# A change to a kernel

A Trainium2 kernel in Tile for eight cores. Each change is traced through the code before it is run; then its result is given, and at the end why.

## The reference

~~~python
import jax, jax.numpy as jnp
from jax import lax
import numpy as np
D_MODEL = 1024
BATCH = 1
SEQ = 512
DEPTH = 1
MEM_LEN = 256
CONV_WIDTH = 512
CONV_K = 3
HG_HEADS = 4
HG_F = 128
HG_I = 128
HG_QK = HG_HEADS * HG_F
HG_WIDTH = HG_HEADS * HG_I
HG_CHUNK = 32
MEM_HEADS = 4
MEM_HEAD_DIM = 128
MEM_WIDTH = MEM_HEADS * MEM_HEAD_DIM
N_BRANCH = 3
BRANCH_WIDTH = 512
D_FF = 4 * D_MODEL
ALPHA = (2.0 * DEPTH) ** 0.25
BETA = (8.0 * DEPTH) ** -0.25
LN_EPS = 1e-5
RMS_EPS = 1e-6
IN_SPLITS = (CONV_WIDTH, CONV_WIDTH, CONV_WIDTH, HG_QK, HG_QK, HG_WIDTH, HG_WIDTH, MEM_WIDTH, D_MODEL, D_MODEL, D_MODEL)
IN_COLS = sum(IN_SPLITS)
kernel_name = "hybrid_conv_hgrn2_memattn_postnorm"
def _layer_norm(x, g, b):
    xf = x.astype(jnp.float32)
    mu = jnp.mean(xf, axis=-1, keepdims=True)
    var = jnp.mean(jnp.square(xf - mu), axis=-1, keepdims=True)
    y = (xf - mu) * lax.rsqrt(var + LN_EPS) * g.astype(jnp.float32) + b.astype(jnp.float32)
    return y.astype(x.dtype)
def _short_conv_mixer(gate_b, gate_c, h, conv_w):
    u = gate_c * h
    seq = u.shape[1]
    u_pad = jnp.pad(u, ((0, 0), (CONV_K - 1, 0), (0, 0)))
    y = u_pad[:, 0:seq] * conv_w[0]
    for tap in range(1, CONV_K):
        y = y + u_pad[:, tap:tap + seq] * conv_w[tap]
    return gate_b * y
def _hgrn2_mixer(q, f_logit, i, g, lb, norm_w):
    bsz, seq, _ = q.shape
    n_chunk = seq // HG_CHUNK
    f32 = jnp.float32
    fl = f_logit.astype(f32)
    lb = lb.astype(f32)
    sig = jax.nn.sigmoid(fl)
    log_f = jnp.log(lb + (1.0 - lb) * sig)
    k = (1.0 - lb) * jax.nn.sigmoid(-fl)
    def to_chunks(t, d):
        return t.reshape(bsz, n_chunk, HG_CHUNK, HG_HEADS, d).transpose(0, 3, 1, 2, 4)
    qc = to_chunks(jax.nn.silu(q.astype(f32)), HG_F)
    kc = to_chunks(k, HG_F)
    vc = to_chunks(i.astype(f32), HG_I)
    bc = jnp.cumsum(to_chunks(log_f, HG_F), axis=3)
    b_ref = bc[:, :, :, HG_CHUNK // 2 - 1:HG_CHUNK // 2, :]
    b_last = bc[:, :, :, -1:, :]
    causal = jnp.tril(jnp.ones((HG_CHUNK, HG_CHUNK), dtype=bool))
    scores = jnp.einsum('bhntf,bhnsf->bhnts', qc * jnp.exp(bc - b_ref), kc * jnp.exp(b_ref - bc))
    scores = jnp.where(causal, scores, 0.0)
    o_intra = jnp.einsum('bhnts,bhnsv->bhntv', scores, vc)
    q_in = qc * jnp.exp(bc)
    k_out = kc * jnp.exp(b_last - bc)
    decay = jnp.exp(b_last[:, :, :, 0, :])
    def step(state, xs):
        q_n, k_n, v_n, dec_n = xs
        o_n = jnp.einsum('bhtf,bhfv->bhtv', q_n, state)
        state = dec_n[..., None] * state + jnp.einsum('bhsf,bhsv->bhfv', k_n, v_n)
        return state, o_n
    xs = (jnp.moveaxis(q_in, 2, 0), jnp.moveaxis(k_out, 2, 0), jnp.moveaxis(vc, 2, 0), jnp.moveaxis(decay, 2, 0))
    init = jnp.zeros((bsz, HG_HEADS, HG_F, HG_I), f32)
    _, o_inter = lax.scan(step, init, xs)
    o = o_intra + jnp.moveaxis(o_inter, 0, 2)
    o = o.transpose(0, 2, 3, 1, 4).reshape(bsz, seq, HG_HEADS, HG_I)
    o = o * lax.rsqrt(jnp.mean(o * o, axis=-1, keepdims=True) + RMS_EPS) * norm_w.astype(f32)
    o = o.reshape(bsz, seq, HG_WIDTH) * jax.nn.silu(g.astype(f32))
    return o.astype(q.dtype)
def _memory_attention(q, mem_k, mem_v):
    bsz, seq, _ = q.shape
    qh = q.reshape(bsz, seq, MEM_HEADS, MEM_HEAD_DIM)
    kh = mem_k.reshape(bsz, MEM_LEN, MEM_HEADS, MEM_HEAD_DIM)
    vh = mem_v.reshape(bsz, MEM_LEN, MEM_HEADS, MEM_HEAD_DIM)
    s = jnp.einsum('bthd,bmhd->bhtm', qh, kh).astype(jnp.float32) * (MEM_HEAD_DIM ** -0.5)
    p = jax.nn.softmax(s, axis=-1).astype(vh.dtype)
    o = jnp.einsum('bhtm,bmhd->bthd', p, vh)
    return o.reshape(bsz, seq, MEM_WIDTH)
def _hybrid_layer(x, mem, lb, w_in, conv_w, hg_norm_w, w_mem_k, w_mem_v, w_branch, b_gate, w_o,
                  ln1_g, ln1_b, w_up, w_down, ln2_g, ln2_b):
    bsz, seq, _ = x.shape
    proj = jnp.einsum('bsd,dc->bsc', x, w_in)
    split_idx = [int(v) for v in np.cumsum(IN_SPLITS)[:-1]]
    cb, cc, ch, hq, hf, hi, hg, mq, ga, gb, gc = jnp.split(proj, split_idx, axis=-1)
    y_a = _short_conv_mixer(cb, cc, ch, conv_w)
    y_b = _hgrn2_mixer(hq, hf, hi, hg, lb, hg_norm_w)
    y_c = _memory_attention(mq, jnp.einsum('bmd,dw->bmw', mem, w_mem_k), jnp.einsum('bmd,dw->bmw', mem, w_mem_v))
    b_ga, b_gb, b_gc = jnp.split(b_gate, N_BRANCH, axis=-1)
    merged = (jax.nn.sigmoid(ga + b_ga) * jnp.einsum('bsw,wd->bsd', y_a, w_branch[0])
              + jax.nn.sigmoid(gb + b_gb) * jnp.einsum('bsw,wd->bsd', y_b, w_branch[1])
              + jax.nn.sigmoid(gc + b_gc) * jnp.einsum('bsw,wd->bsd', y_c, w_branch[2]))
    mixed = jnp.einsum('bsd,de->bse', merged, w_o)
    x = _layer_norm(ALPHA * x + mixed, ln1_g, ln1_b)
    h = jnp.square(jax.nn.relu(jnp.einsum('bsd,df->bsf', x, w_up)))
    x = _layer_norm(ALPHA * x + jnp.einsum('bsf,fd->bsd', h, w_down), ln2_g, ln2_b)
    return x
def setup_float32(seed: int = 0) -> dict:
    key = jax.random.key(0)
    ks = jax.random.split(key, 20)
    nrm = jax.random.normal
    f32 = jnp.float32
    return {
        'x': nrm(ks[0], (BATCH, SEQ, D_MODEL), f32),
        'mem': nrm(ks[1], (BATCH, MEM_LEN, D_MODEL), f32),
        'lower_bounds': 0.02 * nrm(ks[2], (DEPTH, HG_QK), f32),
        'w_in': nrm(ks[3], (DEPTH, D_MODEL, IN_COLS), f32) * D_MODEL ** -0.5,
        'conv_w': nrm(ks[4], (DEPTH, CONV_K, CONV_WIDTH), f32) * CONV_K ** -0.5,
        'hg_norm_w': 1.0 + 0.02 * nrm(ks[5], (DEPTH, HG_I), f32),
        'w_mem_k': nrm(ks[6], (DEPTH, D_MODEL, MEM_WIDTH), f32) * D_MODEL ** -0.5,
        'w_mem_v': nrm(ks[7], (DEPTH, D_MODEL, MEM_WIDTH), f32) * (D_MODEL ** -0.5 * BETA),
        'w_branch': nrm(ks[8], (DEPTH, N_BRANCH, BRANCH_WIDTH, D_MODEL), f32) * (BRANCH_WIDTH ** -0.5 * BETA),
        'b_gate': 0.02 * nrm(ks[9], (DEPTH, N_BRANCH * D_MODEL), f32),
        'w_o': nrm(ks[10], (DEPTH, D_MODEL, D_MODEL), f32) * (D_MODEL ** -0.5 * BETA),
        'ln1_g': 1.0 + 0.02 * nrm(ks[11], (DEPTH, D_MODEL), f32),
        'ln1_b': 0.02 * nrm(ks[12], (DEPTH, D_MODEL), f32),
        'w_up': nrm(ks[13], (DEPTH, D_MODEL, D_FF), f32) * (D_MODEL ** -0.5 * BETA),
        'w_down': nrm(ks[14], (DEPTH, D_FF, D_MODEL), f32) * (D_FF ** -0.5 * BETA),
        'ln2_g': 1.0 + 0.02 * nrm(ks[15], (DEPTH, D_MODEL), f32),
        'ln2_b': 0.02 * nrm(ks[16], (DEPTH, D_MODEL), f32),
    }
def reference_float32(x, mem, lower_bounds, w_in, conv_w, hg_norm_w, w_mem_k, w_mem_v, w_branch, b_gate, w_o,
              ln1_g, ln1_b, w_up, w_down, ln2_g, ln2_b):
    lb_soft = jax.nn.softmax(lower_bounds.astype(jnp.float32), axis=0)
    lb_all = jnp.cumsum(lb_soft, axis=0) - lb_soft[0:1]
    for layer in range(DEPTH):
        x = _hybrid_layer(x, mem, lb_all[layer], w_in[layer], conv_w[layer], hg_norm_w[layer],
                          w_mem_k[layer], w_mem_v[layer], w_branch[layer], b_gate[layer], w_o[layer],
                          ln1_g[layer], ln1_b[layer], w_up[layer], w_down[layer], ln2_g[layer], ln2_b[layer])
    return x
_drawn_inputs = setup_float32
def setup_float32(seed=0):
    import zlib
    import numpy as np
    out = dict(_drawn_inputs(seed))
    spreads = {}
    factors = {'mem': 6.068,
     'hg_norm_w': 64.0,
     'w_mem_k': 6.932,
     'w_mem_v': 5.81,
     'b_gate': 8.0,
     'ln1_g': 7.595,
     'ln1_b': 7.854,
     'ln2_g': 8.165,
     'ln2_b': 8.173}
    for name, (base, spread) in spreads.items():
        noise = np.random.default_rng([zlib.crc32(name.encode()), seed]).standard_normal(out[name].shape)
        drawn = base * np.exp(spread * noise) if base else spread * noise
        out[name] = __import__('jax').numpy.asarray(drawn.astype(out[name].dtype))
    for name, factor in factors.items():
        out[name] = (out[name] * factor).astype(out[name].dtype)
    return out
def setup_inputs():
    return {k: jnp.asarray(v).astype(jnp.bfloat16) for k, v in setup_float32(0).items()}
def reference(**inputs):
    out = reference_float32(**{k: v.astype(jnp.float32) for k, v in inputs.items()})
    return jax.tree.map(lambda v: v.astype(jnp.bfloat16), out)
~~~

## The kernel

This version passes the check below. Parts that the changes do not touch are left out, as marked.

~~~python
import concourse.bass as bass
import concourse.tile as tile
from concourse import mybir
from concourse.masks import make_identity
ALL = ("core_a", "core_b", "hbm")
ALPHA = 2.0 ** 0.25
LN_EPS = 1e-5
RMS_EPS = 1e-6
AF = mybir.ActivationFunctionType
OP = mybir.AluOpType
F32 = mybir.dt.float32
BF = mybir.dt.bfloat16
U16 = mybir.dt.uint16
AX = mybir.AxisListType
def input_shard_spec():
    return {
        "conv_w": (None, None, ALL),
        "w_mem_k": (None, None, ("core_a", "core_b")),
        "w_mem_v": (None, None, ("core_a", "core_b")),
        "w_branch": (None, None, None, ALL),
        "w_o": (None, None, ALL),
        "w_up": (None, None, ALL),
        "w_down": (None, ALL, None),
    }
def kernel(tc, ins, outs):
    nc = tc.nc
    PE, ACT, DVE, POOL, SP = nc.tensor, nc.scalar, nc.vector, nc.gpsimd, nc.sync
    ET = mybir.EngineType
# ... lines 29 to 31 left out
    o_cb, o_cc, o_ch, o_q, o_f, o_i, o_g, o_mq, o_ga = 0, 512, 1024, 1536, 2048, 2560, 3072, 3584, 4096
    with tc.sbuf_pool(name="sb", bufs=1) as sb, tc.sbuf_pool(name="tfp", bufs=12) as ctx_tf, \
# ... lines 34 to 36 left out
        def T(shape, dt, name):
            return sb.tile(shape, dt, name=name)
        def TF(shape, dt, name):
            return ctx_tf.tile(shape, dt, name="tf")
        def P(shape=(128, 512), dt=F32):
            return pp.tile(list(shape), dt, name="ps")
        ev_a = T([128, 8, 256], BF, "ev_a")
        ev_b = T([128, 8, 256], BF, "ev_b")
        ev_c = T([128, 8, 256], BF, "ev_c")
        ev_m = [T([128, 8, 128], BF, f"ev_m{q}") for q in range(4)]
        zall = T([128, 8, 514], BF, "zall")
        ev_z = [zall[:, :, 2 + 128 * q:130 + 128 * q] for q in range(4)]
        ev_s = [T([128, 2, 256], BF, f"ev_s{h}") for h in range(2)]
        ev_p = [T([128, 1026], BF, f"ev_p{t}") for t in range(3)] + [T([128, 2, 514], BF, "ev_p3")]
        ev_pp = [e[:] for e in ev_p[:3]] + [ev_p[3][:, i, :] for i in range(2)]
        ev_oo = [T([128, 8, 256], BF, f"ev_oo{i}") for i in range(2)]
        ev_o = [ev_oo[t // 2][64 * (t % 2):64 * (t % 2) + 64, :, :] for t in range(4)]
        recv = [ev_a[:], ev_b[:], ev_c[:]] + [e[:] for e in ev_m] + ev_z + [e[0:16, :, :] for e in ev_s] + ev_pp + ev_o
        x_sb = T([128, 4, 1024], BF, "x_sb")
        for t in range(4):
            (ACT if t % 2 else SP).dma_start(out=x_sb[:, t, :], in_=x[t * 128:(t + 1) * 128, :])
        ACT.preload_act_table_set("natural_log_exp_and_others")
        warm = T([128, 512], BF, "warm")
        DVE.memset(warm[:], 0.0)
        ident = T([128, 128], BF, "ident")
        make_identity(nc, ident[:])
        scanm = T([128, 512], BF, "scanm")
        POOL.memset(scanm[:], 1.0)
        POOL.memset(scanm[:].rearrange("p (n c) -> p n c", c=128)[:, :, 0:1], 0.0)
        KV = T([128, 2, 640], BF, "KV")
        POOL.memset(KV[:], 0.0)
        xT = T([128, 8, 512], BF, "xT")
        pidg = POOL.partition_id()
        nw_b = T([128, 1], BF, "nw_b")
        POOL.dma_start(out=nw_b[:], in_=ins["hg_norm_w"][0].rearrange("(p o) -> p o", o=1))
# ... lines 72 to 75 left out
        POOL.dma_start(out=bg_b[:], in_=ins["b_gate"][0].rearrange("(b c) -> c b", b=3)[bass.ds(pidg * 128, 128), :])
        cmask = T([128, 4, 32], BF, "cmask")
        POOL.memset(cmask[:], 1.0)
        POOL.affine_select(out=cmask[:], in_=cmask[:], pattern=[[32, 4], [1, 32]], compare_op=OP.is_ge,
                           fill=0.0, base=0, channel_multiplier=-1)
# ... lines 81 to 93 left out
        with tc.collective(replica_groups=groups, shared_outs=recv, sems=len(recv)) as cc, \
# ... lines 95 to 97 left out
            s_m, s_z, s_s, s_p, s_o = sem[3:7], sem[7:11], sem[11:13], sem[13:18], sem[18:22]
            def bcast(dst, src, sem, **kw):
                dst = dst[tuple([slice(None)] * len(dst.shape))]
                inc = cc.remote_dma_broadcast_einops(dst, src, remote_sem=sem, **kw)
                cc.wait_inc(sem, inc, acquire=[dst])
# ... lines 103 to 106 left out
            pidt = PE.partition_id()
            def wcol(name, pieces):
                n = sum(p[1] for p in pieces)
                w = T([128, 8, n], BF, name)
                c = 0
                for off, k in pieces:
                    SP.dma_start(out=w[:, :, c:c + k],
                                 in_=w_in[:, bass.ds(off, k)].rearrange("(k p) n -> p k n", p=128))
                    c += k
                return w
            wf = wcol("wf", [(hd * 128 + o_f, 128)])
            wq = wcol("wq", [(hd * 128 + o_q, 128)])
            wi = wcol("wi", [(hd * 128 + o_i, 128)])
            wgg = wcol("wgg", [(hd * 128 + o_g, 128)])
            wcv = wcol("wcv", [(pid * 64 + o_cb, 64), (pid * 64 + o_cc, 64), (pid * 64 + o_ch, 64)])
            mem_sb = T([128, 2, 1024], BF, "mem_sb")
            SP.dma_start(out=mem_sb[:], in_=mem.rearrange("(t p) d -> p t d", p=128))
            wk = T([128, 8, 128], BF, "wk")
            wv = T([128, 8, 128], BF, "wv")
            def wmem(w, nm):
                SP.dma_start(out=w[:], in_=ins[nm][0].rearrange("(p k) n -> p k n", k=8))
            wmq = wcol("wmq", [(hd * 128 + o_mq, 128)])
            wmem(wk, "w_mem_k")
            wmem(wv, "w_mem_v")
# ... lines 131 to 144 left out
            wdn = T([128, 4, 1024], BF, "wdn")
            gbo = T([128, 2, 128], BF, "gbo")
            gb2r = T([4, 2, 256], BF, "gb2r")
            def late_loads(which):
                if which == 0:
                    DVE.memset(wo[0:1, 0, 0:1], 0.0)
                    SP.dma_start(out=wo[:], in_=ins["w_o"][0].rearrange("(r p) c -> p r c", p=128))
                    SP.dma_start(out=wup[:, :, 0:256], in_=ins["w_up"][0][:, 0:256].rearrange("(r p) c -> p r c", p=128))
                elif which == 1:
                    DVE.memset(wup[0:1, 0, 256:257], 0.0)
                    SP.dma_start(out=wup[:, :, 256:512], in_=ins["w_up"][0][:, 256:512].rearrange("(r p) c -> p r c", p=128))
                elif which == 2:
                    DVE.memset(gbo[0:1, 0, 0:1], 0.0)
                    for i, nm in enumerate(("g", "b")):
                        SP.dma_start(out=gbo[:, i, :], in_=ins["ln1_" + nm][0][bass.ds(pid * 128, 128)]
                                     .rearrange("(o d) -> o d", o=1).to_broadcast([128, 128]))
                        SP.dma_start(out=gb2r[:, i, :], in_=ins["ln2_" + nm][0].rearrange("(c d) -> c d", c=4))
                else:
                    DVE.memset(wdn[0:1, 0, 0:1], 0.0)
                    SP.dma_start(out=wdn[:], in_=ins["w_down"][0].rearrange("(r p) c -> p r c", p=128))
            pw_ = P()
            for _ in range(6):
                PE.matmul(pw_[:], lhsT=warm[:, 0:128], rhs=warm[:], start=True, stop=True)
            for t in range(4):
                p = P((128, 1024), BF)
                for k in range(8):
                    PE.transpose(p[:, k * 128:(k + 1) * 128], x_sb[:, t, k * 128:(k + 1) * 128], ident[:])
                for kk in range(2):
                    o = xT[:, 4 * kk:4 * kk + 4, t * 128:(t + 1) * 128]
                    i_ = p[:, kk * 512:(kk + 1) * 512].rearrange("p (k t) -> p k t", k=4)
                    if kk:
                        ACT.copy(out=o, in_=i_)
                    else:
                        DVE.tensor_copy(out=o, in_=i_)
            own = bass.ds((pidt % 2) * 256, 256)
            ownv = bass.ds((pidv % 2) * 256, 256)
            def proj(w, m=128):
                p = P()
                for k in range(8):
                    PE.matmul(p[:m, :], lhsT=w[:, k, 0:m], rhs=xT[:, k, :], start=(k == 0), stop=(k == 7))
                return p
            def proj_own(w):
                p = P((128, 256))
                for k in range(8):
                    PE.matmul(p[:], lhsT=w[:, k, :], rhs=xT[:, k, own], start=(k == 0), stop=(k == 7))
                return p
            fc = TF([128, 512], F32, "fc")
            pf = proj(wf)
            DVE.tensor_scalar(out=fc[:], in0=pf[:], scalar1=-44.0, scalar2=None, op0=OP.max)
            ef = TF([128, 512], F32, "ef")
            ACT.activation(out=ef[:], in_=fc[:], func=AF.Exp, scale=-1.0)
            Lf = TF([128, 512], F32, "Lf")
            ACT.activation(out=Lf[:], in_=ef[:], func=AF.Ln, bias=1.0)
            cs = TF([128, 512], F32, "cs")
            DVE.tensor_tensor_scan(out=cs[:], data0=scanm[:], data1=Lf[:], initial=0.0, op0=OP.mult, op1=OP.add)
            fL = TF([128, 512], F32, "fL")
            POOL.tensor_tensor(out=fL[:], in0=fc[:], in1=Lf[:], op=OP.add)
            pq = proj_own(wq)
            eq = TF([128, 256], F32, "eq")
            ACT.activation(out=eq[:], in_=pq[:], func=AF.Exp, scale=-1.0)
            DVE.tensor_scalar(out=eq[:], in0=eq[:], scalar1=1.5e19, scalar2=None, op0=OP.min)
            csv = cs[:].rearrange("p (n c) -> p n c", c=32)
            Rr = csv[:, :, 15:16]
            d1 = TF([128, 512], F32, "d1")
            DVE.tensor_tensor(out=d1[:].rearrange("p (n c) -> p n c", c=32), in0=csv,
                              in1=Rr.to_broadcast([128, 16, 32]), op=OP.subtract)
# ... lines 211 to 262 left out
            ACT.activation(out=eg[:], in_=pgg[:], func=AF.Exp, scale=-1.0)
            def proj_cv(c):
                p = P((128, 256))
                for k in range(8):
                    for h in range(2):
                        PE.matmul(p[64 * h:64 * h + 64, :], lhsT=wcv[:, k, 64 * c:64 * c + 64],
                                  rhs=xT[:, k, 256 * h:256 * h + 256], start=(k == 0), stop=(k == 7))
                return p
            pch = proj_cv(2)
            pcc = proj_cv(1)
            pcb = proj_cv(0)
            pkT = P(dt=BF)
            for b in range(3):
                PE.transpose(pkT[:, b * 128:(b + 1) * 128], kb[:, b, :], ident[:])
            kbT = T([128, 3, 128], BF, "kbT")
            DVE.tensor_copy(out=kbT[:], in_=pkT[:, 0:384].rearrange("p (b f) -> p b f", b=3))
            DVE.tensor_scalar(out=eg[:], in0=eg[:], scalar1=1.5e19, scalar2=None, op0=OP.min)
            ch = TF([128, 256], F32, "ch")
            ACT.copy(out=ch[:], in_=pch[:])
            cb = TF([128, 256], F32, "cb")
            ACT.copy(out=cb[:], in_=pcb[:])
            pS = P((128, 256))
            for b in range(2):
# ... lines 286 to 308 left out
            def tap(k):
                DVE.scalar_tensor_tensor(out=ca[:], in0=upad[:, k:k + 256], scalar=cw[:, k:k + 1], in1=ca[:],
                                         op0=OP.mult, op1=OP.add)
# ... lines 312 to 323 left out
            for k2 in range(2):
                o = memT[:, 4 * k2:4 * k2 + 4, :]
                i_ = mp[k2][:].rearrange("p (j m) -> p j m", j=4)
                if k2:
                    ACT.copy(out=o, in_=i_)
                else:
                    DVE.tensor_copy(out=o, in_=i_)
            ACT.activation(out=eg[:], in_=eg[:], func=AF.Ln, bias=1.0)
            ACT.activation(out=eg[:], in_=eg[:], func=AF.Exp, scale=-1.0)
            pmq = proj_own(wmq)
            mq = T([128, 256], BF, "mq")
            tap(1)
            tap(2)
            ya = T([128, 256], BF, "ya")
            DVE.tensor_tensor(out=ya[:], in0=cb[:], in1=ca[:], op=OP.mult)
            bcast(ev_a, ya[:], s_a, repeat="R p f -> S p R f")
            DVE.tensor_scalar(out=mq[:], in0=pmq[:], scalar1=128.0 ** -0.5, scalar2=None, op0=OP.mult)
            gs = TF([128, 256], F32, "gs")
            DVE.scalar_tensor_tensor(out=gs[:], in0=pgg[:], scalar=nw[:, 0:1], in1=eg[:], op0=OP.mult, op1=OP.mult)
            po = P((128, 256))
            for b in range(2):
                PE.matmul(po[:, b * 128:(b + 1) * 128], lhsT=vi[:, bass.ds((pidt % 2) * 2 + b, 1), :].rearrange("p o v -> p (o v)"),
                          rhs=Am[:, b, :], start=(b == 0), stop=False, skip_group_check=True)
            for b in range(2):
                PE.matmul(po[:, b * 128:(b + 1) * 128], lhsT=Sall[:, bass.ds((pidt % 2) * 2 + b, 1), :].rearrange("p o v -> p (o v)"),
                          rhs=qb[:, b, :], start=False, stop=(b == 1), skip_group_check=True)
            pk = P((128, 256))
            for k in range(8):
                PE.matmul(pk[:], lhsT=wk[:, k, :], rhs=memT[:, k, :], start=(k == 0), stop=(k == 7))
            o2 = T([128, 256], BF, "o2")
            ACT.activation(out=o2[:], in_=po[:], func=AF.Square)
            KT = T([128, 256], BF, "KT")
            DVE.tensor_copy(out=KT[:], in_=pk[:])
            og = TF([128, 256], F32, "og")
            DVE.tensor_tensor(out=og[:], in0=po[:], in1=gs[:], op=OP.mult)
            pv_ = P((128, 256))
            def values(t):
                for k in range(8):
                    PE.matmul(pv_[:, t * 128:(t + 1) * 128], lhsT=memT[:, k, t * 128:(t + 1) * 128], rhs=wv[:, k, :],
                              start=(k == 0), stop=(k == 7))
# ... lines 364 to 376 left out
            for t in range(2):
                DVE.reduce_max(out=mx[t][:], in_=pA[t][:], axis=AX.X, negate=True)
                ACT.activation(out=pe[:, t, :], in_=pA[t][:], func=AF.Exp, bias=mx[t][:], accum_out=sm[:, t:t + 1])
            ACT.preload_act_table_set("sigmoid_and_others")
            yb = T([128, 256], BF, "yb")
            DVE.tensor_tensor(out=yb[:], in0=og[:], in1=rl[:], op=OP.mult)
            bcast(ev_b, yb[:], s_b, repeat="R p f -> S p R f")
            POOL.tensor_copy(out=wa[64:128, :, :], in_=wa[0:64, :, :])
            DVE.reciprocal(out=sm[:], in_=sm[:])
            Dn = T([128, 2, 128], BF, "Dn")
            for t in range(2):
                DVE.tensor_scalar(out=Dn[:, t, :], in0=ident[:], scalar1=sm[:, t:t + 1], scalar2=None, op0=OP.mult)
            def tok(h):
                return slice(256 * h, 256 * h + 256)
            gate = T([128, 3, 512], BF, "gate")
            def gates(b, h):
                p = P((128, 256))
                for k in range(8):
                    PE.matmul(p[:], lhsT=wg[b][:, k, :], rhs=xT[:, k, tok(h)], start=(k == 0), stop=(k == 7))
                ACT.activation(out=gate[:, b, tok(h)], in_=p[:], func=AF.Sigmoid, bias=bg[:, b:b + 1])
# ... lines 397 to 441 left out
            DVE.tensor_copy(out=zall[:, :, 0:2], in_=pgt[:].rearrange("p (i k) -> p k i", i=2))
            cgb = T([128, 4, 128], BF, "cgb")
            POOL.memset(cgb[:], 0.0)
            g1o = T([128, 1], F32, "g1o")
            DVE.tensor_copy(out=g1o[:], in_=zall[:, bass.ds(pidv, 1), 0:1].rearrange("p o i -> p (o i)"))
            pab = [None] * 4
            pcs = [None] * 4
            mab = [T([128, 128], BF, f"mab{q}") for q in range(4)]
            def branch_ab(c):
                for r in range(8):
                    for h in range(2):
                        PE.matmul(pab[c + 2 * h][:, 0, :], lhsT=wa[64 * h:64 * h + 64, r, :],
                                  rhs=ev_a[64 * h:64 * h + 64, r, 128 * c:128 * c + 128], start=(r == 0), stop=(r == 7))
                for h in range(2):
                    for hh in range(4):
                        PE.matmul(pab[c + 2 * h][:, 1, :], lhsT=wb[:, hh, :], rhs=ev_b[:, 2 * hh + h, 128 * c:128 * c + 128],
                                  start=(hh == 0), stop=(hh == 3))
            def merge_ab(q):
                m2 = TF([128, 2, 128], BF, "m2")
                DVE.tensor_tensor(out=m2[:], in0=pab[q][:], in1=gate[:, 0:2, 128 * q:128 * q + 128], op=OP.mult)
                DVE.tensor_tensor(out=mab[q][:], in0=m2[:, 0, :], in1=m2[:, 1, :], op=OP.add)
            def branch_c(q):
                h, c = q // 2, q % 2
                p = P((128, 128))
                for hh in range(4):
                    PE.matmul(p[:], lhsT=wc[:, hh, :], rhs=ev_c[:, 2 * hh + h, 128 * c:128 * c + 128],
                              start=(hh == 0), stop=(hh == 3))
                mb = T([128, 128], BF, f"mb{q}")
                DVE.tensor_tensor(out=mb[:], in0=p[:], in1=gate[:, 2, 128 * q:128 * q + 128], op=OP.mult)
                DVE.tensor_tensor(out=mb[:], in0=mb[:], in1=mab[q][:], op=OP.add)
                bcast(ev_m[q], mb[:], s_m[q], repeat="R p f -> S p R f")
# ... lines 473 to 477 left out
            def mix(q):
                tq = slice(128 * q, 128 * q + 128)
                pw = P((128, 128))
                for r in range(8):
                    PE.matmul(pw[:], lhsT=wo[:, r, :], rhs=ev_m[q][:, r, :], start=(r == 0), stop=(r == 7))
                DVE.scalar_tensor_tensor(out=z[:, tq], in0=xT[:, bass.ds(pidv, 1), tq].rearrange("p o t -> p (o t)"),
                                         scalar=ALPHA, in1=pw[:], op0=OP.mult, op1=OP.add)
                DVE.tensor_scalar(out=zg[:, tq], in0=z[:, tq], scalar1=g1o[:], scalar2=None, op0=OP.mult)
                bcast(ev_z[q], zg[:, tq], s_z[q], repeat="R p f -> S p R f")
                ACT.activation(out=z2[:, tq], in_=z[:, tq], func=AF.Square)
            def stats(h):
                pst = P((128, 256))
                PE.matmul(pst[:], lhsT=e01[:, 0, :], rhs=z[:, tok(h)], start=True, stop=False)
                PE.matmul(pst[:], lhsT=e01[:, 1, :], rhs=z2[:, tok(h)], start=False, stop=True)
                DVE.tensor_copy(out=st[h][:, 0, :], in_=pst[:2, :])
                DVE.tensor_tensor(out=st[h][:, 1, :], in0=pst[:2, :], in1=st[h][:, 0, :], op=OP.subtract)
                bcast(ev_s[h][0:16, :, :], st[h][:], s_s[h], repeat="R p h f -> S (p R) h f")
            def tokmajor(h):
                pzt = P((128, 256), BF)
                for t2 in range(2):
                    t = 2 * h + t2
                    PE.transpose(pzt[:, t2 * 128:(t2 + 1) * 128], z[:, t * 128:(t + 1) * 128], ident[:])
                ACT.copy(out=zt[:, 2 * h:2 * h + 2, :], in_=pzt[:].rearrange("p (t d) -> p t d", t=2))
            for q in range(4):
                pab[q] = P((128, 2, 128))
            branch_ab(0)
            branch_ab(1)
            merge_ab(0)
            merge_ab(1)
            branch_c(0)
            branch_c(1)
            late_loads(1)
            gates(0, 1)
            gates(1, 1)
            merge_ab(2)
            merge_ab(3)
# ... lines 514 to 519 left out
            branch_c(3)
            tokmajor(0)
            late_loads(2)
            hT = T([128, 4, 512], BF, "hT")
            r2 = T([128, 4], F32, "r2")
            ab = T([128, 2, 128], F32, "ab")
            xn = T([128, 4, 128], F32, "xn")
            xr = x_sb
            POOL.memset(xr[:], 0.0)
            pu = [[None] * 4 for _ in range(2)]
            corrL = T([128, 512], BF, "corrL")
            def up(h, m):
                pu[h][m] = P()
                for r in range(8):
                    lo = 2 if h else 0
                    PE.matmul(pu[h][m][:, lo:258], lhsT=wup[:, r, m * 128:(m + 1) * 128],
                              rhs=zall[:, r, 256 * h + lo:256 * h + 258], start=(r == 0), stop=(r == 7), skip_group_check=True)
                if h == 0:
                    ACT.copy(out=cgb[:, m, :].rearrange("p (i c) -> p i c", c=32)[:, 0:2, 0:1],
                             in_=pu[h][m][:, 0:2].unsqueeze(2))
            def corr(m):
                p = P((128, 128), BF)
                PE.transpose(p[:], cgb[:, m, :], ident[:])
                ACT.copy(out=corrL[:, m * 128:(m + 1) * 128], in_=p[:])
            xst = [None] * 2
            def up_stats(h):
                ptm = P((128, 4))
                pst = P((128, 512))
                for i in range(2):
                    for hl in range(2):
                        PE.matmul(pst[:, i * 256:(i + 1) * 256], lhsT=sel[:, i, :], rhs=ev_s[h][:, hl, :],
                                  start=(hl == 0), stop=(hl == 1))
                for t2 in range(2):
                    for hl in range(2):
                        PE.matmul(ptm[:, 2 * t2:2 * t2 + 2], lhsT=ev_s[h][:, hl, t2 * 128:(t2 + 1) * 128],
                                  rhs=sel[:, :, 0], start=(hl == 0), stop=(hl == 1))
                var = TF([64, 256], F32, "var")
                ACT.activation(out=var[:], in_=pst[0:64, 0:256], func=AF.Square)
                DVE.tensor_scalar(out=corrR[h][0:1, :], in0=pst[0:1, 0:256], scalar1=-1.0, scalar2=None, op0=OP.mult)
                DVE.tensor_tensor(out=var[:], in0=pst[0:64, 256:512], in1=var[:], op=OP.subtract)
                DVE.tensor_scalar(out=var[:], in0=var[:], scalar1=0.0, scalar2=None, op0=OP.max)
                ACT.activation(out=var[:], in_=var[:], func=AF.Ln, bias=eps_r[0:64, 1:2])
                ACT.activation(out=corrR[h][32:33, :], in_=var[32:33, :], func=AF.Exp, scale=0.5)
                tm = T([128, 2, 2], F32, f"tm{h}")
                DVE.tensor_copy(out=tm[:], in_=ptm[:].rearrange("p (t i) -> p t i", i=2))
                xst[h] = tm
            def residual(h):
                tm = xst[h]
                vt = T([128, 2, 2], F32, f"vt{h}")
                DVE.tensor_tensor(out=vt[:, :, 0:1], in0=tm[:, :, 0:1], in1=tm[:, :, 0:1], op=OP.mult)
                DVE.tensor_tensor(out=vt[:, :, 0:1], in0=tm[:, :, 1:2], in1=vt[:, :, 0:1], op=OP.subtract)
                DVE.tensor_scalar(out=vt[:, :, 0:1], in0=vt[:, :, 0:1], scalar1=0.0, scalar2=LN_EPS,
                                  op0=OP.max, op1=OP.add)
                ACT.activation(out=vt[:, :, 1:2], in_=vt[:, :, 0:1], func=AF.Ln)
                ACT.activation(out=vt[:, :, 1:2], in_=vt[:, :, 1:2], func=AF.Exp, scale=-0.5)
                DVE.reciprocal(out=r2[:, 2 * h:2 * h + 2].unsqueeze(2), in_=vt[:, :, 0:1])
                for t2 in range(2):
                    t = 2 * h + t2
                    POOL.tensor_scalar(out=xn[:, t, :], in0=zt[:, t, :], scalar1=tm[:, t2, 0:1],
                                       scalar2=vt[:, t2, 1:2], op0=OP.subtract, op1=OP.mult)
                POOL.tensor_tensor(out=xn[:, 2 * h:2 * h + 2, :], in0=xn[:, 2 * h:2 * h + 2, :],
                                   in1=ab[:, 0, :].unsqueeze(1).to_broadcast([128, 2, 128]), op=OP.mult)
                POOL.tensor_tensor(out=xr[:, 2 * h:2 * h + 2, bass.ds(pidg * 128, 128)], in0=xn[:, 2 * h:2 * h + 2, :],
                                   in1=ab[:, 1, :].unsqueeze(1).to_broadcast([128, 2, 128]), op=OP.add)
            def up_end(h, m):
                PE.matmul(pu[h][m][:, 2:258], lhsT=corrL[:, m * 128:(m + 1) * 128], rhs=corrR[h][:], start=False, stop=True,
                          skip_group_check=True)
                ru = TF([128, 256], F32, "ru")
                ACT.activation(out=ru[:], in_=pu[h][m][:, 2:258], func=AF.Relu)
                if m % 2:
                    ACT.activation(out=hT[:, m, tok(h)], in_=ru[:], func=AF.Square)
                else:
                    DVE.tensor_tensor(out=hT[:, m, tok(h)], in0=ru[:], in1=ru[:], op=OP.mult)
            up(0, 0)
            up(0, 1)
            mix(2)
            mix(3)
            stats(1)
            late_loads(3)
            up_stats(0)
            corr(0)
            up(0, 2)
            corr(1)
            up_end(0, 0)
            up(0, 3)
            corr(2)
            up_end(0, 1)
            tokmajor(1)
            POOL.tensor_scalar(out=ab[:], in0=gbo[:], scalar1=ALPHA, scalar2=None, op0=OP.mult)
            residual(0)
            up(1, 0)
            corr(3)
            up_end(0, 2)
            up(1, 1)
            up_end(0, 3)
            up_stats(1)
            up(1, 2)
            up_end(1, 0)
            up(1, 3)
            for m in (1, 2, 3):
                up_end(1, m)
            residual(1)
            R16 = T([128, 16], BF, "R16")
            mR = T([128, 64], BF, "mR")
            DVE.tensor_reduce(out=R16[:], in_=ident[:].rearrange("q (r p) -> q p r", p=16), axis=AX.X, op=OP.add)
            for c in range(4):
                DVE.tensor_copy(out=sumR[:, c, :].rearrange("q (p c) -> q p c", c=4)[:, :, c:c + 1], in_=R16[:].unsqueeze(2))
            DVE.tensor_scalar(out=mR[:].rearrange("q (p c) -> q p c", c=4), in0=R16[:].unsqueeze(2).to_broadcast([128, 16, 4]),
                              scalar1=-1.0 / 1024, scalar2=None, op0=OP.mult)
            E4 = T([4, 128], BF, "E4")
            DVE.tensor_copy(out=E4[:].rearrange("q (p c) -> q p c", c=4), in_=ident[0:4, 0:4].unsqueeze(1).to_broadcast([4, 32, 4]))
            part = [T([128, 1026], BF, f"part{t}") for t in range(3)] + [T([128, 2, 514], BF, "part3")]
            rs = T([128, 4, 4], F32, "rs")
            def down(t, between=None):
                if t < 3:
                    pieces = [(0, 512, part[t][:, 0:512]), (512, 512, part[t][:, 512:1024])]
                else:
                    pieces = [(0, 512, part[3][:, 0, 0:512]), (512, 256, part[3][:, 1, 0:256]), (768, 256, part[3][:, 1, 256:512])]
                for i, (c0, n, o) in enumerate(pieces):
                    if i and between:
                        between()
                        between = None
                    p = P((128, n))
                    for m in range(4):
                        PE.matmul(p[:], lhsT=hT[:, m, t * 128:(t + 1) * 128], rhs=wdn[:, m, c0:c0 + n],
                                  start=(m == 0), stop=(m == 3))
                    DVE.scalar_tensor_tensor(out=o, in0=p[:], scalar=r2[:, t:t + 1], in1=xr[:, t, c0:c0 + n],
                                             op0=OP.mult, op1=OP.add, accum_out=rs[:, t, i:i + 1])
                    if t == 3 and i == 0:
                        DVE.tensor_copy(out=part[3][:, 0, 512:514], in_=rs[:, 3, 0:2])
                        bcast(ev_pp[3], part[3][:, 0, :], s_p[3], rearrange="R (S p) d -> S (R p) d")
                if t < 3:
                    DVE.tensor_copy(out=part[t][:, 1024:1026], in_=rs[:, t, 0:2])
                    bcast(ev_pp[t], part[t][:], s_p[t], rearrange="R (S p) d -> S (R p) d")
                else:
                    DVE.tensor_copy(out=part[3][:, 1, 512:514], in_=rs[:, 3, 1:3])
                    bcast(ev_pp[4], part[3][:, 1, :], s_p[4], rearrange="R (S p) d -> S (R p) d")
# ... lines 657 to 669 left out
                def quarter(c):
                    for i, t in enumerate(tiles):
                        PE.matmul(y[64 * i:64 * i + 64, :], lhsT=sumR[:, c, :], rhs=col(t, 256 * c, 256),
                                  start=(c == 0), stop=(c == 3))
                def mean(j):
                    for i in range(len(tiles)):
                        PE.matmul(pmu[64 * i:64 * i + 64, :], lhsT=mR[:], rhs=sums[i][j], start=(j == 0), stop=(j == nsum - 1))
# ... lines 677 to 697 left out
            def ln2b(tiles, n, yg, rstd):
                yo = T([n, 256], BF, f"yo{tiles[0]}")
                DVE.scalar_tensor_tensor(out=yo[:], in0=yg[:], scalar=rstd[:], in1=gb2[0:n, 1, :], op0=OP.mult, op1=OP.add)
                for i, t in enumerate(tiles):
                    bcast(ev_o[t], yo[64 * i:64 * i + 64, :], s_o[t], repeat="R p f -> S p R f")
            ov = out.rearrange("(t r p) (c d) -> t (p c) r d", t=4, r=8, c=4)
            def store(t):
                (ACT if t % 2 else SP).dma_start(out=ov[t], in_=ev_o[t])
            POOL.memset(rs[:], 0.0)
            down(0)
            gb2 = T([128, 2, 256], BF, "gb2")
            pg2 = P()
            for i in range(2):
                PE.matmul(pg2[:, i * 256:(i + 1) * 256], lhsT=E4[:], rhs=gb2r[:, i, :], start=True, stop=True)
            ACT.copy(out=gb2[:], in_=pg2[:].rearrange("p (i d) -> p i d", i=2))
            down(1)
            down(2)
            ra, la = red([0, 1]), []
# ... lines 716 to 724 left out
~~~

## The check

Each version is built for the chip and then run in the instruction-level simulator with its race detector on. The run must end, and the outputs must be finite and agree with the reference within bounds. A version can fail by a data race, a semaphore race, a deadlock, NaN or inf, wrong values, a read of memory that it has not written, or a refusal by the build. The simulator fills memory that was never written with NaN and refuses most reads of bytes that still belong to an earlier tile. Tile gives a tile its slot at its first write; tiles of one tag take their slots in the order in which the code first writes them, while other ready work may be reordered; a deadlock over slots is found when the kernel is built.

## Change 1, to the kernel above

~~~diff
--- before.py
+++ after.py
@@ -52,9 +52,9 @@
         ev_oo = [T([128, 8, 256], BF, f"ev_oo{i}") for i in range(2)]
         ev_o = [ev_oo[t // 2][64 * (t % 2):64 * (t % 2) + 64, :, :] for t in range(4)]
         recv = [ev_a[:], ev_b[:], ev_c[:]] + [e[:] for e in ev_m] + ev_z + [e[0:16, :, :] for e in ev_s] + ev_pp + ev_o
-        x_sb = T([128, 4, 1024], BF, "x_sb")
+        x_sb = [T([128, 2, 1024], BF, f"x_sb{h}") for h in range(2)]
         for t in range(4):
-            (ACT if t % 2 else SP).dma_start(out=x_sb[:, t, :], in_=x[t * 128:(t + 1) * 128, :])
+            (ACT if t % 2 else SP).dma_start(out=x_sb[t // 2][:, t % 2, :], in_=x[t * 128:(t + 1) * 128, :])
         ACT.preload_act_table_set("natural_log_exp_and_others")
         warm = T([128, 512], BF, "warm")
         DVE.memset(warm[:], 0.0)
@@ -118,7 +118,7 @@
             wq = wcol("wq", [(hd * 128 + o_q, 128)])
             wi = wcol("wi", [(hd * 128 + o_i, 128)])
             wgg = wcol("wgg", [(hd * 128 + o_g, 128)])
-            wcv = wcol("wcv", [(pid * 64 + o_cb, 64), (pid * 64 + o_cc, 64), (pid * 64 + o_ch, 64)])
+            wcv = wcol("wcv", [(pid * 64 + o_ch, 64), (pid * 64 + o_cc, 64), (pid * 64 + o_cb, 64)])
             mem_sb = T([128, 2, 1024], BF, "mem_sb")
             SP.dma_start(out=mem_sb[:], in_=mem.rearrange("(t p) d -> p t d", p=128))
             wk = T([128, 8, 128], BF, "wk")
@@ -149,10 +149,11 @@
                 if which == 0:
                     DVE.memset(wo[0:1, 0, 0:1], 0.0)
                     SP.dma_start(out=wo[:], in_=ins["w_o"][0].rearrange("(r p) c -> p r c", p=128))
-                    SP.dma_start(out=wup[:, :, 0:256], in_=ins["w_up"][0][:, 0:256].rearrange("(r p) c -> p r c", p=128))
                 elif which == 1:
-                    DVE.memset(wup[0:1, 0, 256:257], 0.0)
-                    SP.dma_start(out=wup[:, :, 256:512], in_=ins["w_up"][0][:, 256:512].rearrange("(r p) c -> p r c", p=128))
+                    DVE.memset(wup[0:1, 0, 0:1], 0.0)
+                    for i in range(2):
+                        SP.dma_start(out=wup[:, :, 256 * i:256 * i + 256],
+                                     in_=ins["w_up"][0][:, 256 * i:256 * i + 256].rearrange("(r p) c -> p r c", p=128))
                 elif which == 2:
                     DVE.memset(gbo[0:1, 0, 0:1], 0.0)
                     for i, nm in enumerate(("g", "b")):
@@ -168,7 +169,7 @@
             for t in range(4):
                 p = P((128, 1024), BF)
                 for k in range(8):
-                    PE.transpose(p[:, k * 128:(k + 1) * 128], x_sb[:, t, k * 128:(k + 1) * 128], ident[:])
+                    PE.transpose(p[:, k * 128:(k + 1) * 128], x_sb[t // 2][:, t % 2, k * 128:(k + 1) * 128], ident[:])
                 for kk in range(2):
                     o = xT[:, 4 * kk:4 * kk + 4, t * 128:(t + 1) * 128]
                     i_ = p[:, kk * 512:(kk + 1) * 512].rearrange("p (k t) -> p k t", k=4)
@@ -199,6 +200,11 @@
             DVE.tensor_tensor_scan(out=cs[:], data0=scanm[:], data1=Lf[:], initial=0.0, op0=OP.mult, op1=OP.add)
             fL = TF([128, 512], F32, "fL")
             POOL.tensor_tensor(out=fL[:], in0=fc[:], in1=Lf[:], op=OP.add)
+            rs = T([128, 4, 4], F32, "rs")
+            POOL.memset(rs[:], 0.0)
+            xr = x_sb
+            for h in range(2):
+                POOL.memset(xr[h][:], 0.0)
             pq = proj_own(wq)
             eq = TF([128, 256], F32, "eq")
             ACT.activation(out=eq[:], in_=pq[:], func=AF.Exp, scale=-1.0)
@@ -268,12 +274,12 @@
                         PE.matmul(p[64 * h:64 * h + 64, :], lhsT=wcv[:, k, 64 * c:64 * c + 64],
                                   rhs=xT[:, k, 256 * h:256 * h + 256], start=(k == 0), stop=(k == 7))
                 return p
-            pch = proj_cv(2)
+            pch = proj_cv(0)
             pcc = proj_cv(1)
-            pcb = proj_cv(0)
             pkT = P(dt=BF)
             for b in range(3):
                 PE.transpose(pkT[:, b * 128:(b + 1) * 128], kb[:, b, :], ident[:])
+            pcb = proj_cv(2)
             kbT = T([128, 3, 128], BF, "kbT")
             DVE.tensor_copy(out=kbT[:], in_=pkT[:, 0:384].rearrange("p (b f) -> p b f", b=3))
             DVE.tensor_scalar(out=eg[:], in0=eg[:], scalar1=1.5e19, scalar2=None, op0=OP.min)
@@ -332,14 +338,9 @@
             ACT.activation(out=eg[:], in_=eg[:], func=AF.Exp, scale=-1.0)
             pmq = proj_own(wmq)
             mq = T([128, 256], BF, "mq")
+            DVE.tensor_scalar(out=mq[:], in0=pmq[:], scalar1=128.0 ** -0.5, scalar2=None, op0=OP.mult)
             tap(1)
             tap(2)
-            ya = T([128, 256], BF, "ya")
-            DVE.tensor_tensor(out=ya[:], in0=cb[:], in1=ca[:], op=OP.mult)
-            bcast(ev_a, ya[:], s_a, repeat="R p f -> S p R f")
-            DVE.tensor_scalar(out=mq[:], in0=pmq[:], scalar1=128.0 ** -0.5, scalar2=None, op0=OP.mult)
-            gs = TF([128, 256], F32, "gs")
-            DVE.scalar_tensor_tensor(out=gs[:], in0=pgg[:], scalar=nw[:, 0:1], in1=eg[:], op0=OP.mult, op1=OP.mult)
             po = P((128, 256))
             for b in range(2):
                 PE.matmul(po[:, b * 128:(b + 1) * 128], lhsT=vi[:, bass.ds((pidt % 2) * 2 + b, 1), :].rearrange("p o v -> p (o v)"),
@@ -354,8 +355,9 @@
             ACT.activation(out=o2[:], in_=po[:], func=AF.Square)
             KT = T([128, 256], BF, "KT")
             DVE.tensor_copy(out=KT[:], in_=pk[:])
-            og = TF([128, 256], F32, "og")
-            DVE.tensor_tensor(out=og[:], in0=po[:], in1=gs[:], op=OP.mult)
+            ya = T([128, 256], BF, "ya")
+            DVE.tensor_tensor(out=ya[:], in0=cb[:], in1=ca[:], op=OP.mult)
+            bcast(ev_a, ya[:], s_a, repeat="R p f -> S p R f")
             pv_ = P((128, 256))
             def values(t):
                 for k in range(8):
@@ -378,6 +380,10 @@
                 DVE.reduce_max(out=mx[t][:], in_=pA[t][:], axis=AX.X, negate=True)
                 ACT.activation(out=pe[:, t, :], in_=pA[t][:], func=AF.Exp, bias=mx[t][:], accum_out=sm[:, t:t + 1])
             ACT.preload_act_table_set("sigmoid_and_others")
+            gs = TF([128, 256], F32, "gs")
+            DVE.scalar_tensor_tensor(out=gs[:], in0=pgg[:], scalar=nw[:, 0:1], in1=eg[:], op0=OP.mult, op1=OP.mult)
+            og = TF([128, 256], F32, "og")
+            DVE.tensor_tensor(out=og[:], in0=po[:], in1=gs[:], op=OP.mult)
             yb = T([128, 256], BF, "yb")
             DVE.tensor_tensor(out=yb[:], in0=og[:], in1=rl[:], op=OP.mult)
             bcast(ev_b, yb[:], s_b, repeat="R p f -> S p R f")
@@ -447,15 +453,16 @@
             pab = [None] * 4
             pcs = [None] * 4
             mab = [T([128, 128], BF, f"mab{q}") for q in range(4)]
-            def branch_ab(c):
+            def branch_a(c):
                 for r in range(8):
                     for h in range(2):
                         PE.matmul(pab[c + 2 * h][:, 0, :], lhsT=wa[64 * h:64 * h + 64, r, :],
                                   rhs=ev_a[64 * h:64 * h + 64, r, 128 * c:128 * c + 128], start=(r == 0), stop=(r == 7))
-                for h in range(2):
-                    for hh in range(4):
-                        PE.matmul(pab[c + 2 * h][:, 1, :], lhsT=wb[:, hh, :], rhs=ev_b[:, 2 * hh + h, 128 * c:128 * c + 128],
-                                  start=(hh == 0), stop=(hh == 3))
+            def branch_b(q):
+                h, c = q // 2, q % 2
+                for hh in range(4):
+                    PE.matmul(pab[q][:, 1, :], lhsT=wb[:, hh, :], rhs=ev_b[:, 2 * hh + h, 128 * c:128 * c + 128],
+                              start=(hh == 0), stop=(hh == 3))
             def merge_ab(q):
                 m2 = TF([128, 2, 128], BF, "m2")
                 DVE.tensor_tensor(out=m2[:], in0=pab[q][:], in1=gate[:, 0:2, 128 * q:128 * q + 128], op=OP.mult)
@@ -500,13 +507,17 @@
                 ACT.copy(out=zt[:, 2 * h:2 * h + 2, :], in_=pzt[:].rearrange("p (t d) -> p t d", t=2))
             for q in range(4):
                 pab[q] = P((128, 2, 128))
-            branch_ab(0)
-            branch_ab(1)
+            branch_a(0)
+            branch_b(0)
             merge_ab(0)
+            branch_a(1)
+            branch_b(1)
             merge_ab(1)
             branch_c(0)
             branch_c(1)
             late_loads(1)
+            branch_b(2)
+            branch_b(3)
             gates(0, 1)
             gates(1, 1)
             merge_ab(2)
@@ -520,23 +531,34 @@
             branch_c(3)
             tokmajor(0)
             late_loads(2)
+            R16 = T([128, 16], BF, "R16")
+            mR = T([128, 64], BF, "mR")
+            DVE.tensor_reduce(out=R16[:], in_=ident[:].rearrange("q (r p) -> q p r", p=16), axis=AX.X, op=OP.add)
+            for c in range(4):
+                DVE.tensor_copy(out=sumR[:, c, :].rearrange("q (p c) -> q p c", c=4)[:, :, c:c + 1], in_=R16[:].unsqueeze(2))
+            DVE.tensor_scalar(out=mR[:].rearrange("q (p c) -> q p c", c=4), in0=R16[:].unsqueeze(2).to_broadcast([128, 16, 4]),
+                              scalar1=-1.0 / 1024, scalar2=None, op0=OP.mult)
+            E4 = T([4, 128], BF, "E4")
+            DVE.tensor_copy(out=E4[:].rearrange("q (p c) -> q p c", c=4), in_=ident[0:4, 0:4].unsqueeze(1).to_broadcast([4, 32, 4]))
             hT = T([128, 4, 512], BF, "hT")
             r2 = T([128, 4], F32, "r2")
             ab = T([128, 2, 128], F32, "ab")
             xn = T([128, 4, 128], F32, "xn")
-            xr = x_sb
-            POOL.memset(xr[:], 0.0)
             pu = [[None] * 4 for _ in range(2)]
             corrL = T([128, 512], BF, "corrL")
-            def up(h, m):
-                pu[h][m] = P()
-                for r in range(8):
-                    lo = 2 if h else 0
-                    PE.matmul(pu[h][m][:, lo:258], lhsT=wup[:, r, m * 128:(m + 1) * 128],
-                              rhs=zall[:, r, 256 * h + lo:256 * h + 258], start=(r == 0), stop=(r == 7), skip_group_check=True)
-                if h == 0:
-                    ACT.copy(out=cgb[:, m, :].rearrange("p (i c) -> p i c", c=32)[:, 0:2, 0:1],
-                             in_=pu[h][m][:, 0:2].unsqueeze(2))
+            def up(q, ms):
+                h, lo = q // 2, 2 + 128 * (q % 2)
+                for m in ms:
+                    if q % 2 == 0:
+                        pu[h][m] = P()
+                    e = 2 if q == 0 else 0
+                    for r in range(8):
+                        PE.matmul(pu[h][m][:, lo - e:lo + 128], lhsT=wup[:, r, m * 128:(m + 1) * 128],
+                                  rhs=zall[:, r, 128 * q + 2 - e:128 * q + 130], start=(r == 0 and q % 2 == 0),
+                                  stop=(r == 7), skip_group_check=True)
+                    if e:
+                        ACT.copy(out=cgb[:, m, :].rearrange("p (i c) -> p i c", c=32)[:, 0:2, 0:1],
+                                 in_=pu[h][m][:, 0:2].unsqueeze(2))
             def corr(m):
                 p = P((128, 128), BF)
                 PE.transpose(p[:], cgb[:, m, :], ident[:])
@@ -579,7 +601,7 @@
                                        scalar2=vt[:, t2, 1:2], op0=OP.subtract, op1=OP.mult)
                 POOL.tensor_tensor(out=xn[:, 2 * h:2 * h + 2, :], in0=xn[:, 2 * h:2 * h + 2, :],
                                    in1=ab[:, 0, :].unsqueeze(1).to_broadcast([128, 2, 128]), op=OP.mult)
-                POOL.tensor_tensor(out=xr[:, 2 * h:2 * h + 2, bass.ds(pidg * 128, 128)], in0=xn[:, 2 * h:2 * h + 2, :],
+                POOL.tensor_tensor(out=xr[h][:, :, bass.ds(pidg * 128, 128)], in0=xn[:, 2 * h:2 * h + 2, :],
                                    in1=ab[:, 1, :].unsqueeze(1).to_broadcast([128, 2, 128]), op=OP.add)
             def up_end(h, m):
                 PE.matmul(pu[h][m][:, 2:258], lhsT=corrL[:, m * 128:(m + 1) * 128], rhs=corrR[h][:], start=False, stop=True,
@@ -590,46 +612,45 @@
                     ACT.activation(out=hT[:, m, tok(h)], in_=ru[:], func=AF.Square)
                 else:
                     DVE.tensor_tensor(out=hT[:, m, tok(h)], in0=ru[:], in1=ru[:], op=OP.mult)
-            up(0, 0)
-            up(0, 1)
+            POOL.tensor_scalar(out=ab[:], in0=gbo[:], scalar1=ALPHA, scalar2=None, op0=OP.mult)
+            up(0, (0, 1))
+            up_stats(0)
+            up(0, (2, 3))
+            corr(0)
+            corr(1)
+            up(1, (0, 1))
             mix(2)
+            up_end(0, 0)
             mix(3)
+            up_end(0, 1)
+            up(1, (2,))
             stats(1)
             late_loads(3)
-            up_stats(0)
-            corr(0)
-            up(0, 2)
-            corr(1)
-            up_end(0, 0)
-            up(0, 3)
             corr(2)
-            up_end(0, 1)
+            corr(3)
+            up(1, (3,))
+            up_end(0, 2)
             tokmajor(1)
-            POOL.tensor_scalar(out=ab[:], in0=gbo[:], scalar1=ALPHA, scalar2=None, op0=OP.mult)
+            up_end(0, 3)
             residual(0)
-            up(1, 0)
-            corr(3)
-            up_end(0, 2)
-            up(1, 1)
-            up_end(0, 3)
+            up(2, (0, 1))
             up_stats(1)
-            up(1, 2)
+            up(2, (2, 3))
+            gb2 = T([128, 2, 256], BF, "gb2")
+            pg2 = P()
+            for i in range(2):
+                PE.matmul(pg2[:, i * 256:(i + 1) * 256], lhsT=E4[:], rhs=gb2r[:, i, :], start=True, stop=True)
+            ACT.copy(out=gb2[:], in_=pg2[:].rearrange("p (i d) -> p i d", i=2))
+            up(3, (0,))
             up_end(1, 0)
-            up(1, 3)
-            for m in (1, 2, 3):
-                up_end(1, m)
             residual(1)
-            R16 = T([128, 16], BF, "R16")
-            mR = T([128, 64], BF, "mR")
-            DVE.tensor_reduce(out=R16[:], in_=ident[:].rearrange("q (r p) -> q p r", p=16), axis=AX.X, op=OP.add)
-            for c in range(4):
-                DVE.tensor_copy(out=sumR[:, c, :].rearrange("q (p c) -> q p c", c=4)[:, :, c:c + 1], in_=R16[:].unsqueeze(2))
-            DVE.tensor_scalar(out=mR[:].rearrange("q (p c) -> q p c", c=4), in0=R16[:].unsqueeze(2).to_broadcast([128, 16, 4]),
-                              scalar1=-1.0 / 1024, scalar2=None, op0=OP.mult)
-            E4 = T([4, 128], BF, "E4")
-            DVE.tensor_copy(out=E4[:].rearrange("q (p c) -> q p c", c=4), in_=ident[0:4, 0:4].unsqueeze(1).to_broadcast([4, 32, 4]))
+            up(3, (1,))
+            up_end(1, 1)
+            up(3, (2,))
+            up_end(1, 2)
+            up(3, (3,))
+            up_end(1, 3)
             part = [T([128, 1026], BF, f"part{t}") for t in range(3)] + [T([128, 2, 514], BF, "part3")]
-            rs = T([128, 4, 4], F32, "rs")
             def down(t, between=None):
                 if t < 3:
                     pieces = [(0, 512, part[t][:, 0:512]), (512, 512, part[t][:, 512:1024])]
@@ -643,7 +664,7 @@
                     for m in range(4):
                         PE.matmul(p[:], lhsT=hT[:, m, t * 128:(t + 1) * 128], rhs=wdn[:, m, c0:c0 + n],
                                   start=(m == 0), stop=(m == 3))
-                    DVE.scalar_tensor_tensor(out=o, in0=p[:], scalar=r2[:, t:t + 1], in1=xr[:, t, c0:c0 + n],
+                    DVE.scalar_tensor_tensor(out=o, in0=p[:], scalar=r2[:, t:t + 1], in1=xr[t // 2][:, t % 2, c0:c0 + n],
                                              op0=OP.mult, op1=OP.add, accum_out=rs[:, t, i:i + 1])
                     if t == 3 and i == 0:
                         DVE.tensor_copy(out=part[3][:, 0, 512:514], in_=rs[:, 3, 0:2])
@@ -703,13 +724,7 @@
             ov = out.rearrange("(t r p) (c d) -> t (p c) r d", t=4, r=8, c=4)
             def store(t):
                 (ACT if t % 2 else SP).dma_start(out=ov[t], in_=ev_o[t])
-            POOL.memset(rs[:], 0.0)
             down(0)
-            gb2 = T([128, 2, 256], BF, "gb2")
-            pg2 = P()
-            for i in range(2):
-                PE.matmul(pg2[:, i * 256:(i + 1) * 256], lhsT=E4[:], rhs=gb2r[:, i, :], start=True, stop=True)
-            ACT.copy(out=gb2[:], in_=pg2[:].rearrange("p (i d) -> p i d", i=2))
             down(1)
             down(2)
             ra, la = red([0, 1]), []
~~~

### Trace

1. Hunks in diff order:
 - `x_sb` becomes a list of two [128,2,1024] tiles, with DMAs and transposes re-indexed by `t // 2`, `t % 2`.
 - `wcv` pieces go from cb,cc,ch to ch,cc,cb.
 - `late_loads(0)` loses the first `wup` half; `late_loads(1)` loads both after a one-element memset.
 - `rs` and its memset, and the memset of `xr`, move up to just after `fL`.
 - `proj_cv` indices change, and `pcb` moves behind the `pkT` transposes.
 - `mq` moves before the taps, `ya` and its broadcast after `KT`, and `gs`/`og` after the softmax loop.
 - `branch_ab` splits into `branch_a(c)` and `branch_b(q)`.
 - `R16`, `mR`, `sumR`, `E4` move earlier.
 - `up(h,m)` becomes `up(q,ms)` over quarters.
 - The up/mix/stats/corr schedule is reordered; `gb2`/`pg2` and `ab` move earlier.
 - `down` reads `xr[t // 2][:, t % 2, ...]`.

2. `x_sb` indices. t=0 writes tile 0 row 0, t=1 tile 0 row 1, t=3 tile 1 row 1; the transposes read the same pairs. Total bytes stay 2 × 4096 = 8192 per partition. In `down`, t=2 reads `xr[1][:, 0, ...]`. `residual(1)` writes `xr[1][:, :, ds(pidg*128,128)]` from `xn[:, 2:4, :]`, shape [128,2,128] on both sides. Indices agree.

3. Does the early `POOL.memset(xr[h][:], 0.0)` destroy x before its last use? Its readers are the 32 transposes, coded before `pf`. The memset comes later in the code, so the tile-history dependencies make POOL wait for them. `mix` takes its residual from `xT`, not `x_sb`. A three-index use of `x_sb` in an unprinted line would no longer index a list, and those lines are unchanged. The zeros outside this core's 128 columns still precede the additions in `residual`.

4. `rs` is cleared once by POOL and afterwards written only by `accum_out=rs[:, t, i:i + 1]`. No printed line between uses it. The bytes read at t=3, `rs[:, 3, 0:2]` and `rs[:, 3, 1:3]`, are either accumulated or zero.

5. `wcv`: block 0 now holds ch, 1 cc, 2 cb. `pch = proj_cv(0)`, `pcc = proj_cv(1)`, `pcb = proj_cv(2)` match, and `ACT.copy(out=cb[:], in_=pcb[:])` stays after `pcb`. A swap of cb with another block here would have given wrong values; the three new indices rule it out.

6. `wup`. Is either half read before loading? The printed readers are only in `up`, first called after `late_loads(1)`. The memset touches element 0 of row 0, and the i=0 DMA overwrites it afterwards by WAW. The i=1 DMA writes columns 256:512, disjoint. Both transfers cover all 512 columns.

7. `ya`, `gs`, `og`. `ya` reads `cb` and `ca` after both taps, and `ev_a` is first read in `branch_a`, much later. `gs` reads `pgg`, `nw`, `eg`; `eg` received its final Exp before. `og` reads `po` and `gs`, and `yb` follows. Each DVE instruction has at most one PSUM tensor input. The order of the broadcasts, a then b, is kept, each with its own semaphore.

8. Do longer lives of `pgg` and `po` exhaust the PSUM slots? The pool depth and the score lines are left out. Visible candidates between them are `pmq`, `pk`, `pv_`, `pA[0]`, `pA[1]`, plus a probable tile behind `rl`. `pmq` is freed by `mq` and `pk` by `KT`, both before `gs` on DVE. Even with `pk` counted, that is `pgg`, `po`, `pk`, `pv_`, two `pA` and one more: seven tiles, under the eight banks. With a shallower pool this might bind; no printed line shows such a depth. In the tf pool, `ca`, `cb`, `eg`, `gs`, `og` stay well below 12.

9. `branch_a(0)` writes `pab[0][:,0,:]` and `pab[2][:,0,:]`, rows 0–63 and 64–127 of the array. Different row tiles target different tiles, hence different banks. `branch_b(0)` then starts in `pab[0][:,1,:]`: `first_mm` clears bits of the bank, not data (the Trainium skill, PSUM page), and the first group is already finished. `merge_ab(0)` reads both halves. `branch_b(2)` and `branch_b(3)` run before `merge_ab(2)` and `merge_ab(3)`, so all four b-halves are written: q=0,1,2,3 each once.

10. `up` by hand. q=0: lo=2, e=2, output 0:130, rhs 0:130, start at r=0. q=1: lo=130, e=0, output 130:258, rhs 130:258, never start. q=2: lo=2, output 2:130, rhs 258:386, start at r=0, new tile. q=3: output 130:258, rhs 386:514, the end of `zall`. Together they cover the old ranges.

11. Does q=1 accumulate onto stale data? q=0's r=0 matmul clears bits for the whole 2 KiB bank, and then sets columns 0:130 only. At q=1, r=0 finds 130:258 clear and overwrites; r=1..7 add. The PSUM page states exactly this overwrite-or-add rule. The tile keeps its slot until `up_end`, so nobody else sets those bits. All 128 output partitions are written, so the quadrant rule adds nothing. For h=1, `up_end` covers 2:258, all set by q=2 and q=3; columns 0:2 are not read.

12. Bank collision: ACT copies `pu[0][m][:, 0:2]` while PE may reach q=1 in the same bank. Both name the same tile, and same-bank accesses of two engines within a tensor are serialized by the framework. The same holds for `merge_ab` against the earlier matmul writes of `pab[q]`.

13. Order of producers: `up_stats(0)`, `corr(0)`, `corr(1)` precede `up_end(0,0)` and `up_end(0,1)`; `corr(2)`, `corr(3)` precede `up_end(0,2)`. `up(1,(m,))` precedes each `up_end(0,m)`: (0,1), then 2, then 3. `up(3,(m,))` precedes each `up_end(1,m)`, and `up_stats(1)` precedes them all. `tokmajor(1)` follows `mix(3)` and precedes `residual(1)`.

14. Is `ev_s[0]` sent before `up_stats(0)`? `stats(0)`, `mix(0)` and `mix(1)` lie in unprinted lines. Yet the old sequence from `up(0, 0)` onward prints only `stats(1)`, so `stats(0)` stands earlier. Likewise the old `up(0,0)` already read `zall` up to 258. All cores issue those sends before waiting, so no cross-core cycle appears.

15. Slots in this region: four `pu`, `pst`, `ptm`, two `corr` tiles make eight. `pw` of `mix(2)` may wait for `pst`, whose readers on ACT and DVE need no later PE instruction. At h=1: four `pu`, two statistics tiles and `pg2` make seven, with the old `pu[0]` readers already issued. No cycle.

16. `E4` is written before `pg2`; `gb2r` and `gbo` are loaded in `late_loads(2)`, before `pg2` and `ab`. `sumR` must be created in an unprinted line before its old use; every gap before that use also precedes the new place. `R16` and `mR` keep names and shapes, the latter for `red`, which is partly left out.

17. Forecast: no fault followed. The riskiest new access is the unstarted q=1/q=3 matmul into columns 130:258, closed by `start=(r == 0 and q % 2 == 0)` clearing the full bank beforehand. Residual doubt lies in unprinted pool depths and the lengthened life of `pgg` and `po`. The version is expected to pass.

Verdict before the run: it passes the check (chance of passing: 88 in 100).

### Result

The version passed the check.

## Why change 1 passed

A near version gave wrong values:

~~~text
AssertionError: relative error 6.922285e-01 > 2e-2
assert 0.6922285419940036 < 0.02
~~~

From that version to this one:

~~~diff
--- before.py
+++ after.py
@@ -555,6 +555,6 @@
                     for r in range(8):
                         PE.matmul(pu[h][m][:, lo - e:lo + 128], lhsT=wup[:, r, m * 128:(m + 1) * 128],
-                                  rhs=zall[:, r, 128 * q + 2 - e:128 * q + 130], start=(r == 0), stop=(r == 7),
-                                  skip_group_check=True)
+                                  rhs=zall[:, r, 128 * q + 2 - e:128 * q + 130], start=(r == 0 and q % 2 == 0),
+                                  stop=(r == 7), skip_group_check=True)
                     if e:
                         ACT.copy(out=cgb[:, m, :].rearrange("p (i c) -> p i c", c=32)[:, 0:2, 0:1],
~~~

The fragile place is `up`: one PSUM tile per `h` and `m` is filled by two quarters, then `up_end` adds the correction with `start=False` over `2:258`. The line that keeps it right is `start=(r == 0 and q % 2 == 0)`. The deciding rule is the Trainium skill's PSUM page: a starting matmul clears the `has_written` bits of the whole 2 KiB bank in the quadrants it writes, not only of its own columns, and leaves the data. A later matmul without start overwrites where the bit is clear.

In this version q=0 sets columns 0:130. q=1 finds 130:258 clear, overwrites at r=0 and adds for r=1 to 7. `up_end` then finds every bit set and adds.

The near version differs only in `start=(r == 0)`. Its q=1 start also clears the bits of 0:130. Their sums stay, but `up_end` then overwrites 2:130 with the correction alone. q=3 does the same to q=2. So 256 of 512 token columns of `hT` lose their projection: finite data, `relative error 6.922285e-01 > 2e-2`. The message names no instruction; the tie rests on this being the only differing expression. `skip_group_check=True` stands in both. By the skill's silicon measurements the near version would be wrong on trn2 too; not run there.

The trace in hindsight. Step 11 decided it: the q=0 start clears the full bank, q=1 overwrites then adds, and `up_end` finds 2:258 set. Step 10's ranges recount correctly: outputs 0:130, 130:258, 2:130, 130:258. The trace did not follow the opposite case, a second start at q=1, which is what the near version ran.

Step 8 rested on left-out score lines and pool depth, and step 15 on pool depth. Step 14 placed `stats(0)` in left-out lines, and step 16 did so for the creation of `sumR`. The pass settles those doubts for the build and the simulator: slots sufficed, no unwritten read and no deadlock arose.

To carry over. When one PSUM accumulation is split into column pieces that a later non-starting matmul adds onto as a whole, check that only the first piece issued in that bank starts, since a later start clears the earlier piece's `has_written` bits.
